# A change to a kernel

A Trainium2 kernel in raw Bass. Each change is traced through the code before it is run; then its result is given, and at the end why.

## The inputs

From the reference program:

~~~python
D_MODEL = 1024
BATCH = 1
SEQ = 512
DEPTH = 2
CHUNK = 64
RMS_EPS = 1e-6
S5_WIDTH = 512
S5_GROUP_CH = 16
S5_GROUPS = S5_WIDTH // S5_GROUP_CH
S5_STATE = 64
ML_HEADS = 4
ML_HEAD_DIM = 128
ML_WIDTH = ML_HEADS * ML_HEAD_DIM
ML_CONV = 4
AB_IN = S5_WIDTH + 3 * ML_WIDTH
AB_OUT = S5_WIDTH + ML_WIDTH
SWA_Q_HEADS = 16
SWA_KV_HEADS = 2
SWA_GROUP = SWA_Q_HEADS // SWA_KV_HEADS
SWA_HEAD_DIM = 64
SWA_WINDOW = 128
SWA_WIN_CHUNKS = SWA_WINDOW // CHUNK
SWA_QKV = (SWA_Q_HEADS + 2 * SWA_KV_HEADS) * SWA_HEAD_DIM
N_REL_BUCKETS = 32
REL_MAX_DIST = 128
D_FF = 2816
FFN_CONV = 3
N_EVEN = (DEPTH + 1) // 2
N_ODD = DEPTH // 2
kernel_name = 'hybrid_s5_mlstm_swa_convffn'
~~~

The reference program's inputs, by name, type and shape:

~~~text
x: float32 [1, 512, 1024]
rel_bias: float32 [32, 16]
norm_mix_g: float32 [2, 1024]
norm_ffn_g: float32 [2, 1024]
norm_final_g: float32 [1024]
ffn_w_up: float32 [2, 1024, 5632]
ffn_conv_w: float32 [2, 3, 2816]
ffn_conv_b: float32 [2, 2816]
ffn_w_down: float32 [2, 2816, 1024]
ab_w_in: float32 [1, 1024, 2048]
s5_log_dt: float32 [1, 32]
s5_a_re: float32 [1, 32, 64]
s5_a_im: float32 [1, 32, 64]
s5_b_re: float32 [1, 32, 64, 16]
s5_b_im: float32 [1, 32, 64, 16]
s5_c_re: float32 [1, 32, 16, 64]
s5_c_im: float32 [1, 32, 16, 64]
s5_d: float32 [1, 512]
s5_w_glu: float32 [1, 512, 512]
ml_conv_w: float32 [1, 4, 512]
ml_conv_b: float32 [1, 512]
ml_w_q: float32 [1, 4, 128, 128]
ml_w_k: float32 [1, 4, 128, 128]
ml_w_gates: float32 [1, 1536, 8]
ml_b_gates: float32 [1, 8]
ml_norm_g: float32 [1, 512]
ab_w_out: float32 [1, 1024, 1024]
swa_w_qkv: float32 [1, 1024, 1280]
swa_b_qkv: float32 [1, 1280]
swa_sinks: float32 [1, 16]
swa_w_o: float32 [1, 1024, 1024]
~~~

## The kernel

This version passes the check below. Parts that the changes do not touch are left out, as marked.

~~~python
from contextlib import ExitStack
import numpy as np
import concourse.bass as bass
from concourse import mybir
P = 128
SEQ = 512
DM = 1024
KB = DM // P
D_FF = 2816
FJ = D_FF // P
HEADS = 4
SB = SEQ // P
GROUPS, GCH, STATE = 32, 16, 64
PAIRS = GROUPS // 2
CH = P // GCH
NCH = SEQ // CH
SUP = 8
# ... lines 18 to 23 stand in the diff
T_DN = [T_UP[0] + 2 * FJ, T_UP[1] + 2 * FJ]
T_QKV = T_DN[0] + 3 * KB
NQKV = 11
T_WO = T_QKV + NQKV
T_END = T_DN[1] + 3 * KB
# ... lines 29 to 31 left out
O_DN = [O_UP[0] + 2 * FJ, O_UP[1] + 2 * FJ]
# ... lines 33 to 35 left out
RAWS, RING = 2, 4
COLS = {}
# ... lines 38 to 44 left out
NCOL = sum(w for _, w in COLS.values())
def used_count(t):
    return t + 1 if t < T_QK else t + 1 - 3
class Steps:
    def __init__(self, sem):
        self.sem, self.n, self.i, self.per = sem, 0, None, 0
    def up(self, ins):
        ins.then_inc(self.sem, 1)
        self.n += 1
    def value(self):
        return self.n if self.i is None else self.i * self.per + self.n
# ... lines 56 to 60 left out
def build(nc, wstream, xT, params, bc, consts, band, outT, u_scratch, y_scratch):
# ... lines 62 to 64 left out
    def sem(name):
        return ctx.enter_context(nc.semaphore(name))
    top = [nc.sbuf_base + (-nc.sbuf_base) % 64]
    def at(name, shape, offset, dt=f32):
        return nc.alloc_sbuf_tensor_at(name, shape, dt, offset=offset)
# ... lines 70 to 78 left out
    xn_at = top[0]
    xhi = sb("xhi", [P, KB, SEQ], f32r)
    xlo = sb("xlo", [P, KB, SEQ], f32r)
    con = sb("con", [P, 2, P])
    ident, tri = con[:, 0, :], con[:, 1, :]
    ones = sb("ones", [P, P])
    mean_w = sb("mean_w", [P, P])
    rstd = sb("rstd", [P, SEQ])
    sq = sb("sq", [P, 2, SEQ])
    ssum_at = top[0]
    ssum = sb("ssum", [P, SEQ])
    prm = sb("prm", [P, NCOL + 1])
    def col(name, j=0, parts=P):
        o = COLS[name][0] + j
        return prm[0:parts, o:o + 1]
    def cols(name, parts=P):
        o, n = COLS[name]
        return prm[0:parts, o:o + n]
    base = top[0]
    end = nc.sbuf_usable_end
    def plan(*items, start=base):
        o, out = start, []
        for name, shape, dt in items:
            out.append(at(name, shape, o, dt))
            o += size(shape)
        assert o <= end, (items[0][0], o - end)
        return out
# ... lines 106 to 111 left out
    F2 = [P, PAIRS, P]
    (fre, fim, gre, gim, m1re, m1im, uc, uperm, xchi, xclo, sigo, xs, ksb) = plan(
        ("fre", F2, f32), ("fim", F2, f32), ("gre", F2, f32), ("gim", F2, f32),
        ("m1re", F2, f32), ("m1im", F2, f32), ("uc", [P, GROUPS, NCH], f32), ("uperm", [P, 4, SEQ], f32),
        ("xchi", [P, 4, SEQ], f32r), ("xclo", [P, 4, SEQ], f32r), ("sigo", [P, 4, SEQ], f32),
        ("xs", [P, 2, PAIRS, NCH + 1], f32), ("ksb", [P, GCH, GROUPS], f32))
    o0 = base + 6 * size(F2) + 3 * 8192
    toep = at("toep", [P, CH, GCH, GROUPS], base + 2 * size(F2))
    xin = at("xin", [P, KB, SEQ], base + 4 * size(F2))
    qT = at("qT", [P, HEADS, SEQ], base + 4 * size(F2))
    kT = at("kT", [P, HEADS, SEQ], base + 5 * size(F2))
    vT = at("vT", [P, HEADS, SEQ], base + 6 * size(F2) + 8192)
    vtok = at("vtok", [P, HEADS, SB, P], base + 6 * size(F2) + 16384)
    yaf = at("yaf", [P, 4, SEQ], base + 6 * size(F2) + 16384)
# ... lines 126 to 134 stand in the diff
    s5x_at = tail + 4096 + 2112 + 4096 + 4096 + 2560
    q_re, q_im = plan(("q_re", [P, SUP, PAIRS], f32), ("q_im", [P, SUP, PAIRS], f32),
                      start=s5x_at)
# ... lines 138 to 145 stand in the diff
    arow = at("arow", [HEADS, SEQ], xn_at + 15 * 2048)
    nmrow = at("nmrow", [HEADS, 2, SEQ], ssum_at - 4096)
    (aq, akd, avT, vwin, bandsb, sbuf2, pbuf, ptb, obuf, st) = plan(
        ("aq", [P, 8, SEQ], f32), ("akd", [P, 2, WIN + SEQ], f32), ("avT", [P, WIN + SEQ], f32),
        ("vwin", [P, NC, P], f32), ("bandsb", [P, 8, P], f32), ("sbuf2", [P, 2, SEQ], f32),
        ("pbuf", [P, 2, SEQ], f32), ("ptb", [P, 2, SEQ], f32), ("obuf", [P, 8, SEQ], f32), ("st", [P, 2, 8, 4], f32))
    assert base + 16384 + 2 * 2304 + 2304 + 4096 + 4096 + 12288 + 16384 + 256 <= h_at
    outb = at("outb", [P, KB, SEQ], base)
    bank = [ctx.enter_context(nc.psum_tensor(f"bank{b}", [P, SEQ], f32)) for b in range(8)]
    raw_in = [sem(f"raw_in{s}") for s in range(RAWS)]
    hi_done, lo_done = sem("hi_done"), sem("lo_done")
    tile_used = sem("tile_used")
    out_freed = sem("out_freed")
    params_in, x_in, band_in = sem("params_in"), sem("x_in"), sem("band_in")
    consts_set = sem("consts_set")
    pads_set = sem("pads_set")
    sq_done, acc_done = sem("sq_done"), sem("acc_done")
    sum_clear = sem("sum_clear")
    mean_done, rstd_done, rms_done = sem("mean_done"), sem("rstd_done"), sem("rms_done")
    h_done = sem("h_done")
    xhi_done, xlo_done = sem("xhi_done"), sem("xlo_done")
    dve_step, act_step, pool_step = sem("dve_step"), sem("act_step"), sem("pool_step")
    conv_done, silu_done, a_done, ahi_done, alo_done = (sem(n) for n in (
        "conv_done", "silu_done", "a_done", "ahi_done", "alo_done"))
    u_saved, u_back = sem("u_saved"), sem("u_back")
    s5_recip, prep_done = sem("s5_recip"), sem("prep_done")
    ybhi_done, oahi_done, oalo_done = sem("ybhi_done"), sem("oahi_done"), sem("oalo_done")
    yahi_done = sem("yahi_done")
    mconv_done, xcf_done, xchi_done, xclo_done = (sem(n) for n in ("mconv_done", "xcf_done", "xchi_done", "xclo_done"))
    o_scaled, sigo_done = sem("o_scaled"), sem("sigo_done")
    dt_done, g_built, f_built, lam_sq = sem("dt_done"), sem("g_built"), sem("f_built"), sem("lam_sq")
    k_ready, k_copied, k_final, toep_clear, toep_built = (sem(n) for n in (
        "k_ready", "k_copied", "k_final", "toep_clear", "toep_built"))
    m1_ready, m1_copied = sem("m1_ready"), sem("m1_copied")
    s5in_ready, s5in_copied, scan_done = sem("s5in_ready"), sem("s5in_copied"), sem("scan_done")
    qk_ready, qk_copied, gates_ready, gates_copied, fsel_ready = (sem(n) for n in (
        "qk_ready", "qk_copied", "gates_ready", "gates_copied", "fsel_ready"))
    absf_done, expf_done, lnf_done, rows_done, sum_rows, emrow_done = (sem(n) for n in (
# ... lines 184 to 200 stand in the diff
    out_done, out_saved = sem("out_done"), sem("out_saved")
    block = ctx.enter_context(nc.Block())
    def wait_tile_used(eng, t):
        if isinstance(t, tuple):
            eng.wait_ge(tile_used, t[1] * t[2] + used_count(t[0]))
# ... lines 206 to 212 left out
    def _(sp):
        pairs_of = wstream.rearrange("(r s) p f -> r s p f", s=RAWS)
        sp.dma_start(con[:, :, :], consts).then_inc(params_in, 16)
        sp.dma_start(prm[:, 0:NCOL], params).then_inc(params_in, 16)
        for k in range(4):
            sp.dma_start(xin[:, 2 * k:2 * k + 2, :], xT[:, 2 * k:2 * k + 2, :]).then_inc(x_in, 16)
        sp.dma_start(bcp[:, :, :], bc).then_inc(params_in, 16)
        for t in range(RAWS):
            sp.dma_start(raw[:, t, :], wstream[t]).then_inc(raw_in[t], 16)
        def load(t, s, need):
            sp.wait_ge(lo_done, need)
            sp.dma_start(raw[:, s, :], wstream[t]).then_inc(raw_in[s], 16)
        def loads(t0, t1):
            with sp.Fori(t0 // 2, t1 // 2) as r:
                need0, need1 = sp.snap(r * 2 - 1), sp.snap(r * 2)
                sp.wait_ge(lo_done, need0)
                sp.dma_start(raw[:, 0, :], pairs_of[r, 0]).then_inc(raw_in[0], 16)
                sp.wait_ge(lo_done, need1)
                sp.dma_start(raw[:, 1, :], pairs_of[r, 1]).then_inc(raw_in[1], 16)
        loads(2, 10)
        sp.wait_ge(out_freed, 4)
        sp.dma_start(u_scratch.rearrange("m p s c -> p m (s c)"), uperm[:, :, :]).then_inc(u_saved, 16)
        sp.wait_ge(u_saved, 16)
        for s in range(CH):
            src = u_scratch.rearrange("m (g i) s c -> i (m g) s c", i=GCH)[:, :, CH - 1 - s, :]
            sp.dma_start(uc[s * GCH:(s + 1) * GCH, :, :], src).then_inc(u_back, 16)
        loads(10, T_QK)
        load(T_QK, 0, T_QK - 1)
        for t in range(T_QK + 1, T_OUT + 3):
            load(t, t % RAWS, t - 1)
        sp.wait_ge(k_final, 1)
        sp.wait_ge(toep_clear, 1)
        for t in range(CH):
# ... lines 246 to 260 stand in the diff
        load(T_OUT + 4, 1, T_OUT + 3)
        loads(T_OUT + 5, T_QKV + 3)
        sp.wait_ge(tile_used, used_count(T_DN[0] + 3 * KB - 1))
        sp.dma_start(bandsb[:, :, :], band).then_inc(band_in, 16)
        loads(T_QKV + 3, T_END)
        for m in range(KB):
            sp.wait_ge(out_done, m + 1)
            sp.dma_start(outT[:, m, :], outb[:, m, :]).then_inc(out_saved, 16)
        sp.wait_ge(out_saved, 16 * KB)
    @block.gpsimd
    def _(pool):
        steps = Steps(pool_step)
        G = nc.gpsimd
        def do(ins):
            steps.up(ins)
        def settle():
            pool.wait_ge(pool_step, steps.value())
        G.memset(ones[:, :], 1.0)
        G.memset(prm[:, NCOL:NCOL + 1], EPS)
        G.memset(mean_w[:, :], 1.0 / DM).then_inc(consts_set, 1)
        G.memset(xpad[:, 0:3], 0.0)
        G.memset(xs[:, :, :, 0:1], 0.0).then_inc(pads_set, 1)
        def sum_squares(first):
            for m in range(KB):
                add_square(KB * first + m, m)
# ... lines 286 to 298 stand in the diff
        T = S[12:16]
        li = cols("aim")
        def tt(o, a, b, op):
            do(G.tensor_tensor(o, a, b, op))
        def ts(o, a, s1, op0, s2=None, op1=ALU.bypass):
# ... lines 304 to 403 left out
        def axpy(dst, co, prev, a, b, shape):
            tt(a, co[0].to_broadcast(shape), prev[0], ALU.mult)
            half = [shape[0], PAIRS] + list(shape[2:])
# ... lines 407 to 433 left out
    def _(act):
        steps = Steps(act_step)
        A = nc.scalar.activation
# ... lines 437 to 441 left out
        def square(src, n, slot, i=0, per=0):
# ... lines 443 to 463 left out
        for t in range(16):
            split_hi(t + RING) if t + RING <= T_OUT else None
            if 4 <= t < 8:
# ... lines 467 to 470 left out
                A(xcf[:, :], cacc[:, :], ACT.Silu).then_inc(xcf_done, 1)
                act.wait_ge(xcf_done, m + 1)
                A(xchi[:, m, :], xcf[:, :], ACT.Copy).then_inc(xchi_done, 1)
            if t >= 12:
                m = t - 12
                act.wait_ge(out_freed, t + 1)
                A(sigo[:, m, :], sigo[:, m, :], ACT.Sigmoid).then_inc(sigo_done, 1)
        for b in range(8):
            act.wait_ge(m1_ready, b + 1)
            dst = (m1re if b < 4 else m1im)[:, 4 * (b % 4):4 * (b % 4) + 4, :]
            A(dst, bank[5 + b % 2][:, :].rearrange("p (j q) -> p j q", q=P), ACT.Copy).then_inc(m1_copied, 1)
        for r in range(2):
            act.wait_ge(s5in_ready, r + 1)
            for k in range(2):
                ins = A(xs[:, r, 8 * k:8 * k + 8, 1:NCH + 1],
                        bank[4 + 2 * r + k][:, :].rearrange("p (j c) -> p j c", c=NCH), ACT.Copy)
            ins.then_inc(s5in_copied, 1)
        split_hi(T_QK + RING)
        for hd in range(HEADS):
            act.wait_ge(vtok_ready, hd + 1)
            A(vtok[:, hd, :, :], bank[6 + hd % 2][:, :].rearrange("p (s v) -> p s v", v=P),
              ACT.Copy).then_inc(vtok_copied, 1)
        act.wait_ge(fsel_ready, 1)
        A(lf[:, :], bank[5][0:HEADS, :], ACT.Abs).then_inc(absf_done, 1)
        act.wait_ge(absf_done, 1)
        A(lf[:, :], lf[:, :], ACT.Exp, scale=-1.0).then_inc(expf_done, 1)
# ... lines 497 to 525 stand in the diff
            act.wait_ge(gelu_done, m + 1)
            A(xhi[:, m, :], uperm[:, m, :], ACT.Copy).then_inc(gahi_done, 1)
        for m in range(4):
            act.wait_ge(glu_ready, m + 1)
            A(gsig[:, m, :], bank[m][:, :], ACT.Sigmoid).then_inc(glusig_done, 1)
        split_hi(T_GLU + RING)
        split_hi(T_GLU + 1 + RING)
        for m in range(4):
            act.wait_ge(out_freed, O_GLU + m + 1)
            A(xhi[:, m, :], yaf[:, m, :], ACT.Copy).then_inc(yahi_done, 1)
# ... lines 536 to 540 left out
        def mlp(l):
            t0, d0 = T_UP[l], T_DN[l]
            with act.Fori(0, FJ // 2) as i:
                for jj in range(2):
# ... lines 545 to 547 left out
                    A(sbuf[:, :], cbuf[:, :], ACT.Silu).then_inc(silu_done, 1)
                    split_hi(t0 + 2 * jj + 1 + RING, i, 4)
                    act.wait_ge(a_done, i * 2 + (j + 1))
                    A(ahi[:, i * 2 + jj, :], abuf[:, :], ACT.Copy).then_inc(ahi_done, 1)
# ... lines 552 to 577 left out
        for w in range(2 * NC + 2):
# ... lines 579 to 590 left out
            if w >= 2:
# ... lines 592 to 594 left out
                A(obuf[:, 4 * kv:4 * kv + 4, WIN * c:WIN * (c + 1)],
                  bank[7][:, 0:4 * WIN].rearrange("p (j q) -> p j q", q=WIN), ACT.Copy).then_inc(ao_copied, 1)
        act.wait_ge(ao_copied, 2 * NC)
        for m in range(KB):
            A(xhi[:, m, :], obuf[:, m, :], ACT.Copy).then_inc(oahi_done, 1)
# ... lines 600 to 605 left out
    def _(dve):
        steps = Steps(dve_step)
        V = nc.vector
        def settle():
            dve.wait_ge(dve_step, steps.value())
        def split_lo(t, i=0, per=0):
            dve.wait_ge(hi_done, i * per + (t + 1))
            V.tensor_tensor(wlo[:, t % RING, :], raw[:, t % RAWS, :], whi[:, t % RING, :].bitcast(f32),
                            ALU.subtract).then_inc(lo_done, 1)
        def operand_lo(src, g, n, k):
            for m in range(KB):
                dve.wait_ge(xhi_done, KB * k + m + 1)
                V.scalar_tensor_tensor(out=xlo[:, m, :], in0=src[:, m, :], scalar=col(g, m),
                                       in1=xhi[:, m, :].bitcast(f32), op0=ALU.mult,
                                       op1=ALU.subtract).then_inc(xlo_done, 1)
            row_factor(n)
        def row_factor(n):
            dve.wait_ge(rms_done, n + 1)
            V.reciprocal(rstd[:, :], rstd[:, :]).then_inc(rstd_done, 1)
            dve.wait_ge(rstd_done, n + 1)
        dve.wait_ge(params_in, 48)
        dve.wait_ge(x_in, 64)
        for m in range(KB):
            dve.wait_ge(xhi_done, m + 1)
            V.scalar_tensor_tensor(out=xlo[:, m, :], in0=xin[:, m, :], scalar=col("g_mix0", m),
                                   in1=xhi[:, m, :].bitcast(f32), op0=ALU.mult,
# ... lines 632 to 637 stand in the diff
            wait_tile_used(dve, t)
            if t + RING <= T_OUT:
                split_lo(t + RING)
            src = bank[t % 4]
            m = t % 4
            if t < 4:
                V.tensor_tensor(uperm[:, m, :].rearrange("p (s c) -> p c s", s=CH),
                                src[:, :].rearrange("p (c s) -> p c s", s=CH),
                                rstd[:, :].rearrange("p (c s) -> p c s", s=CH), ALU.mult).then_inc(out_freed, 1)
            elif t < 8:
                V.tensor_tensor(xpad[:, 3:], src[:, :], rstd[:, :], ALU.mult).then_inc(out_freed, 1)
                dve.wait_ge(out_freed, t + 1)
                if m:
                    dve.wait_ge(xcf_done, m)
                steps.up(V.tensor_scalar(cacc[:, :], xpad[:, 3:], col("mlw", 4 * m + 3), col("mlb", m),
                                         ALU.mult, ALU.add))
                for w in (2, 1, 0):
                    settle()
                    ins = V.scalar_tensor_tensor(out=cacc[:, :], in0=xpad[:, w:w + SEQ],
                                                 scalar=col("mlw", 4 * m + w), in1=cacc[:, :],
                                                 op0=ALU.mult, op1=ALU.add)
                    if w:
                        steps.up(ins)
                ins.then_inc(mconv_done, 1)
                dve.wait_ge(xchi_done, m + 1)
                V.tensor_tensor(xclo[:, m, :], xcf[:, :], xchi[:, m, :].bitcast(f32),
                                ALU.subtract).then_inc(xclo_done, 1)
            elif t < 12:
                if m == 0:
                    dve.wait_ge(u_saved, 16)
                V.tensor_tensor(vT[:, m, :], src[:, :], rstd[:, :], ALU.mult).then_inc(out_freed, 1)
            else:
                V.tensor_tensor(sigo[:, m, :], src[:, :], rstd[:, :], ALU.mult).then_inc(out_freed, 1)
# ... lines 671 to 689 stand in the diff
        split_lo(T_QK + RING)
        dve.wait_ge(gates_ready, 1)
        V.tensor_scalar(g8[:, :], bank[4][0:8, :], col("bgate", 0, 8), None, ALU.add).then_inc(gates_copied, 1)
        dve.wait_ge(lnf_done, 1)
        steps.up(V.scalar_tensor_tensor(out=lf[:, :], in0=bank[5][0:HEADS, :], scalar=0.0, in1=lf[:, :],
                                        op0=ALU.min, op1=ALU.subtract))
        settle()
        steps.up(V.tensor_tensor_scan(fcum[:, :], ones[0:HEADS, 0:1].to_broadcast([HEADS, SEQ]), lf[:, :], 0.0,
                                      ALU.mult, ALU.add))
        settle()
        steps.up(V.tensor_tensor(arow[:, :], g8[0:HEADS, :], fcum[:, :], ALU.subtract))
        settle()
        steps.up(V.tensor_tensor_scan(lf[:, :], arow[:, :], arow[:, :], 0.0, ALU.max, ALU.max))
        settle()
        V.tensor_tensor(nmrow[:, 1, :], lf[:, :], fcum[:, :], ALU.add).then_inc(sum_rows, 1)
        V.tensor_scalar(nmrow[:, 0, :], lf[:, :], -1.0, None, ALU.mult).then_inc(rows_done, 1)
# ... lines 706 to 760 stand in the diff
                            ALU.subtract).then_inc(galo_done, 1)
        for m in range(4):
            dve.wait_ge(glusig_done, m + 1)
            V.tensor_tensor(yaf[:, m, :].rearrange("p (c s) -> p c s", s=CH),
                            uperm[:, m, :].rearrange("p (s c) -> p c s", s=CH),
                            gsig[:, m, :].rearrange("p (s c) -> p c s", s=CH), ALU.mult).then_inc(out_freed, 1)
        split_lo(T_GLU + RING)
        split_lo(T_GLU + 1 + RING)
        for m in range(4):
            dve.wait_ge(yahi_done, m + 1)
            V.tensor_tensor(xlo[:, m, :], yaf[:, m, :], xhi[:, m, :].bitcast(f32),
                            ALU.subtract).then_inc(ya_done, 1)
        def residual(t0, o0):
            for m in range(KB):
                wait_tile_used(dve, t0 + m)
                split_lo(t0 + m + RING)
                V.tensor_tensor(h[:, m, :], h[:, m, :], bank[(o0 + m) % 4][:, :], ALU.add).then_inc(out_freed, 1)
# ... lines 778 to 836 left out
        for m in range(NQKV):
            wait_tile_used(dve, T_QKV + m)
            split_lo(T_QKV + m + RING)
            dst = aq[:, m, :] if m < 8 else akd[:, m - 8, WIN:] if m < 10 else avT[:, WIN:]
# ... lines 841 to 881 left out
        for m in range(KB):
            dve.wait_ge(oahi_done, m + 1)
            V.tensor_tensor(xlo[:, m, :], obuf[:, m, :], xhi[:, m, :].bitcast(f32),
                            ALU.subtract).then_inc(oalo_done, 1)
# ... lines 886 to 893 left out
    def _(pe):
        MM = nc.tensor.matmul
        def block3(dst, slot, b, rhi, rlo, start, stop):
# ... lines 897 to 899 left out
            return MM(dst, wl, rhi, start=False, stop=stop)
        def product(t, o, i=0, per=0):
            pe.wait_ge(lo_done, i * per + (t + 1))
            if o >= 4:
                pe.wait_ge(out_freed, i * per + (o - 3))
            for b in range(KB):
                ins = block3(bank[o % 4][:, :], t % RING, b, xhi[:, b, :], xlo[:, b, :], b == 0, b == KB - 1)
            ins.then_inc(tile_used, 1)
        def mean(n):
            pe.wait_ge(acc_done, KB * (n + 1))
            MM(bank[7][:, :], mean_w[:, :], ssum[:, :], start=True, stop=True).then_inc(mean_done, 1)
        def transpose(dst, src, k):
            return nc.tensor.transpose(dst, src, ident[0:k, 0:k])
# ... lines 913 to 930 stand in the diff
            for k in range(4):
                ins = transpose(bank[5 + b % 2][:, k * P:(k + 1) * P],
# ... lines 933 to 943 stand in the diff
            ins.then_inc(s5in_ready, 1)
        pe.wait_ge(lo_done, T_QK + 1)
        pe.wait_ge(xclo_done, HEADS)
        for b in range(8):
# ... lines 948 to 951 left out
        for hd in range(HEADS):
            if hd >= 2:
                pe.wait_ge(vtok_copied, hd - 1)
            for s in range(SB):
                ins = transpose(bank[6 + hd % 2][:, s * P:(s + 1) * P], vT[:, hd, s * P:(s + 1) * P], P)
            ins.then_inc(vtok_ready, 1)
        pe.wait_ge(out_freed, O_QK + 8)
        for k in range(12):
            ins = MM(bank[4][0:8, :], cols("wg")[:, 8 * k:8 * k + 8], (qT, kT, vT)[k % 3][:, k // 3, :],
                     start=k == 0, stop=k == 11)
# ... lines 962 to 1019 stand in the diff
            pe.wait_ge(lo_done, t + 1)
            for b in range(4):
                ins = block3(bank[m][:, :], t % RING, 4 * (m % 2) + b, xhi[:, b, :], xlo[:, b, :], b == 0, b == 3)
            ins.then_inc(glu_ready, 1)
        pe.wait_ge(ya_done, 4)
        pe.wait_ge(yb_done, HEADS)
        for m in range(KB):
            product(T_OUT + m, O_OUT + m)
        def mlp(l):
            mean(1 + 2 * l)
# ... lines 1030 to 1033 left out
            with pe.Fori(0, 2) as i:
                for m in range(4):
                    pe.wait_ge(out_freed, i * 4 + (O_DN[l] + m - 3))
                    for part in range(3):
# ... lines 1038 to 1040 left out
                        for k in ks:
                            if k == 0 or k == FJ - 2:
                                pe.wait_ge(alo_done, FJ * (l + 1) - (2 if k == 0 else 0))
                            ins = block3(bank[(O_DN[l] + m) % 4][:, :], t % RING, k - ks[0], ahi[:, k, :],
                                         alo[:, k, :], k == 0, k == FJ - 1)
                        ins.then_inc(tile_used, 1)
# ... lines 1047 to 1052 left out
        for b in range(2):
            for k in range(4):
                c = 4 * b + k
                ins = transpose(bank[4 + b][:, k * P:(k + 1) * P], avT[:, c * WIN:c * WIN + P], P)
            ins.then_inc(vwin_ready, 1)
        pe.wait_ge(vwin_copied, 2)
        for w in range(2 * NC + 2):
            if w < 2 * NC:
# ... lines 1061 to 1063 left out
                for j in range(4):
                    for hf in range(2):
                        r = slice(AHD * hf, AHD * hf + AHD)
                        ins = MM(bank[4 + w % 2][r, j * P:(j + 1) * P],
# ... lines 1068 to 1070 left out
            if 1 <= w <= 2 * NC:
# ... lines 1072 to 1075 left out
                for j in range(4):
                    ins = transpose(bank[6][:, j * P:(j + 1) * P], pbuf[:, v % 2, j * P:(j + 1) * P], P)
                ins.then_inc(apt_ready, 1)
            if w >= 2:
# ... lines 1080 to 1085 left out
                for hf in range(2):
                    ins = MM(bank[7][AHD * hf:AHD * hf + AHD, 0:4 * WIN], vwin[:, c, AHD * kv:AHD * kv + AHD],
# ... lines 1088 to 1108 left out
def kernel(**inputs):
# ... lines 1110 to 1119 left out
    def mlp(l):
        up = _tiles(a["ffn_w_up"][l])
# ... lines 1122 to 1140 left out
    def pairs(v):
        v = v.reshape((PAIRS, P) + v.shape[2:])
        return np.moveaxis(v, 0, 1)
    prm = np.zeros((P, NCOL), f32)
# ... lines 1145 to 1165 left out
    put("aim", pairs(a["s5_a_im"][0]))
    put("wg", a["ml_w_gates"][0].reshape(12, P, 8).transpose(1, 0, 2).reshape(P, 96))
    bc = np.stack([pairs(a["s5_b_re"][0]), pairs(a["s5_b_im"][0]),
                   pairs(a["s5_c_re"][0].transpose(0, 2, 1)), pairs(a["s5_c_im"][0].transpose(0, 2, 1))], axis=1)
    bc = np.ascontiguousarray(bc.reshape(P, 4, PAIRS * GCH))
    consts = np.stack([np.eye(P, dtype=f32), np.triu(np.ones((P, P), f32))], axis=1)
    band = a["rel_bias"][_bucket()]
    band = band.transpose(2, 0, 1).reshape(QH // 2, 2 * WIN, 2 * WIN).transpose(1, 0, 2)
    xT = a["x"][0].T.reshape(KB, P, SEQ).transpose(1, 0, 2)
    nc = bacc.Bacc("TRN2", target_bir_lowering=False, num_devices=1)
    dt = mybir.dt.float32
    arrays = {"wstream": wstream, "xT": xT, "params": prm, "bc": bc, "consts": consts, "band": band}
    arrays = {k: np.ascontiguousarray(v) for k, v in arrays.items()}
# ... lines 1179 to 1185 stand in the diff
    return np.ascontiguousarray(out.transpose(2, 1, 0).reshape(1, SEQ, DM))
~~~

## The check

Each version is built for the chip and then run in the instruction-level simulator with its race detector on. The run must end, and the outputs must be finite and agree with the reference within bounds. A version can fail by a data race, a semaphore race, a deadlock, NaN or inf, wrong values, a read of memory that it has not written, or a refusal by the build. The simulator fills memory that was never written with NaN and refuses most reads of bytes that still belong to an earlier tile. The race detector takes semaphore waits and drains, with what follows from them, as order. Queue order serves between TensorE's matmuls and transposes, except in the row-tile case below; on another engine it does not order a compute instruction's write after an earlier compute instruction's read, whatever the distance. It also counts as data races, when nothing orders them, two engines on one PSUM bank and 32-partition quadrant, reads included; two matmuls from different row tiles of one tiling mode into one bank and quadrant; and two Pool instructions in which different Q7 cores both read or both write the same 16 partitions, the cores being counted from each operand's start partition. A wait on an engine's compute instruction covers its earlier compute instructions. Most reads of SBUF or PSUM bytes last written under another tensor's name are refused, padding included.

## Change 1, to the kernel above

~~~diff
--- before.py
+++ after.py
@@ -18,6 +18,9 @@
 QH, AHD, WIN = 16, 64, 64
 NC = SEQ // WIN
 EPS = 1e-6
+DEN_SCALE = EPS * P / DM
+NUM_BANK = (6, 0, 6, 6)
+Y_AFTER = ((), (), (0, 1), (2, 3))
 EXPM_LOG = 10
 T_IN, T_QK, T_GLU, T_OUT = 0, 16, 17, 19
 T_UP = [27, 114]
@@ -126,9 +129,8 @@
     ysb = at("ysb", [P, GROUPS, NCH], base + 6 * size(F2) + 24576)
     gsig = at("gsig", [P, 4, SEQ], base + 6 * size(F2) + 24576)
     tail = base + 6 * size(F2) + 6 * 8192 + size([P, 2, PAIRS, NCH + 1]) + 2048
-    nmb, emb, ebuf, wbuf, hb, h2 = plan(
-        ("nmb", [P, SEQ], f32), ("emb", [P, SEQ], f32), ("ebuf", [P, 2, SEQ], f32),
-        ("wbuf", [P, 2, SEQ], f32), ("hb", [P, SEQ], f32), ("h2", [P, SEQ], f32), start=tail)
+    ebuf, wbuf, hb = plan(
+        ("ebuf", [P, SB, SEQ], f32), ("wbuf", [P, 2, SEQ], f32), ("hb", [P, 2, SEQ], f32), start=tail)
     bcp, xpad, cacc, xcf, ptmp, sm = plan(
         ("bcp", [P, 4, PAIRS * GCH], f32), ("xpad", [P, 3 + SEQ], f32), ("cacc", [P, SEQ], f32),
         ("xcf", [P, SEQ], f32), ("ptmp", [P, 4, 256], f32), ("sm", [P, 40, PAIRS], f32), start=tail)
@@ -138,8 +140,10 @@
     keep_at = s5x_at + 1024
     acol, = plan(("acol", [P, SB, HEADS], f32), start=keep_at)
     qk2, aj2 = plan(("qk2", [P, 2 * PAIRS, SUP], f32), ("aj2", [P, 2 * PAIRS, SUP], f32), start=ssum_at)
-    st1 = at("st1", [P, 2 * PAIRS, 64], xn_at)
-    st2 = at("st2", [P, 2 * PAIRS, 64], xn_at + 4 * 4 * SEQ * 2)
+    st1 = at("st1", [P, 2 * PAIRS, SUP], xn_at)
+    st2 = at("st2", [P, 2 * PAIRS, SUP], xn_at + 8 * 2048)
+    hsq = at("hsq", [P, SEQ], xn_at + 2048)
+    dsq = at("dsq", [P, 2, SEQ], xn_at + 2 * 2048)
     g8 = at("g8", [8, SEQ], xn_at + 6 * 2048)
     lf = at("lf", [HEADS, SEQ], xn_at + 7 * 2048)
     fcum = at("fcum", [HEADS, SEQ], xn_at + 14 * 2048)
@@ -184,17 +188,15 @@
         "absf_done", "expf_done", "lnf_done", "rows_done", "sum_rows", "emrow_done"))
     acol_ready, acol_copied, vtok_ready, vtok_copied = (sem(n) for n in (
         "acol_ready", "acol_copied", "vtok_ready", "vtok_copied"))
-    nmb_ready, nmb_copied, emb_ready, emb_copied = (sem(n) for n in (
-        "nmb_ready", "nmb_copied", "emb_ready", "emb_copied"))
-    earg_done, e_done, sc_ready, w_done, w_used = (sem(n) for n in (
-        "earg_done", "e_done", "sc_ready", "w_done", "w_used"))
-    hh_done, hsq_done, hms_ready, hms_read, yb_done = (sem(n) for n in (
-        "hh_done", "hsq_done", "hms_ready", "hms_read", "yb_done"))
+    nmb_ready, emb_ready, e_done, sc_ready, w_done, w_used = (sem(n) for n in (
+        "nmb_ready", "emb_ready", "e_done", "sc_ready", "w_done", "w_used"))
+    hsq_done, dsq_done, num_gated, floor_done, hms_ready, hms_added, hfac_done, yb_done = (sem(n) for n in (
+        "hsq_done", "dsq_done", "num_gated", "floor_done", "hms_ready", "hms_added", "hfac_done", "yb_done"))
     y_ready, y_copied, y_saved, y_back, gelu_done = (sem(n) for n in (
         "y_ready", "y_copied", "y_saved", "y_back", "gelu_done"))
     gahi_done, galo_done, glu_ready, glusig_done, ya_done = (sem(n) for n in (
         "gahi_done", "galo_done", "glu_ready", "glusig_done", "ya_done"))
-    x_back, den_abs = sem("x_back"), sem("den_abs")
+    x_back = sem("x_back")
     qkv_done, vwin_ready, vwin_copied = sem("qkv_done"), sem("vwin_ready"), sem("vwin_copied")
     asc_ready, asc_done, aexp_done, anorm_done, apt_ready, apt_copied, ao_ready, ao_copied = (sem(n) for n in (
         "asc_ready", "asc_done", "aexp_done", "anorm_done", "apt_ready", "apt_copied", "ao_ready", "ao_copied"))
@@ -246,15 +248,15 @@
             sp.dma_start(toep[(CH - 1 - t) * GCH:P, t, :, :],
                          ksb[0:(t + 1) * GCH, :, :]).then_inc(toep_built, 16)
         load(T_OUT + 3, 0, T_OUT + 2)
-        sp.wait_ge(y_copied, 4)
-        sp.dma_start(y_scratch.rearrange("s i g c -> (s i) (g c)"),
-                     ysb[:, :, :].rearrange("p g c -> p (g c)")).then_inc(y_saved, 16)
-        sp.wait_ge(y_saved, 16)
-        for m in range(4):
-            for g in range(8):
-                src = y_scratch.rearrange("s i g c -> i g s c")[:, 8 * m + g, :, :]
-                dst = uperm[g * GCH:(g + 1) * GCH, m, :].rearrange("p (s c) -> p s c", s=CH)
-                sp.dma_start(dst, src).then_inc(y_back, 16)
+        for half in range(2):
+            sp.wait_ge(y_copied, 2 * half + 2)
+            for s in range(CH):
+                sp.dma_start(y_scratch.rearrange("g i s c -> s i g c")[s, :, 16 * half:16 * half + 16, :],
+                             ysb[s * GCH:(s + 1) * GCH, 16 * half:16 * half + 16, :]).then_inc(y_saved, 16)
+            sp.wait_ge(y_saved, 16 * CH * (half + 1))
+            for m in (2 * half, 2 * half + 1):
+                sp.dma_start(uperm[:, m, :], y_scratch.rearrange("(m g) i s c -> m (g i) (s c)", g=8)[m]
+                             ).then_inc(y_back, 16)
         sp.wait_ge(yb_done, HEADS)
         sp.wait_ge(galo_done, 4)
         sp.dma_start(h[:, :, :], xT).then_inc(x_back, 16)
@@ -286,13 +288,11 @@
         def add_square(n, m):
             pool.wait_ge(sq_done, n + 1)
             if m == 0:
-                if n:
-                    pool.wait_ge(mean_done, n // KB)
+                pool.wait_ge(mean_done, n // KB)
                 G.tensor_copy(ssum[:, :], sq[:, m % 2, :]).then_inc(acc_done, 1)
             else:
                 pool.wait_ge(acc_done, n)
                 G.tensor_tensor(ssum[:, :], ssum[:, :], sq[:, m % 2, :], ALU.add).then_inc(acc_done, 1)
-        sum_squares(0)
         pool.wait_ge(params_in, 48)
         S = [sm[:, j, :] for j in range(40)]
         lr, zr, zi, wr, wi, pr, pi, mr, mi, den, cr, ci = S[:12]
@@ -497,29 +497,50 @@
         act.wait_ge(expf_done, 1)
         A(lf[:, :], lf[:, :], ACT.Ln, bias=1.0).then_inc(lnf_done, 1)
         act.wait_ge(sum_rows, 1)
-        A(nmrow[:, 1, :], nmrow[:, 1, :], ACT.Exp, scale=-1.0).then_inc(emrow_done, 1)
-        for hd in range(HEADS):
+        A(nmrow[:, 1, :], nmrow[:, 1, :], ACT.Exp, scale=-2.0).then_inc(emrow_done, 1)
+        act.wait_ge(prep_done, 1)
+        act.wait_ge(k_final, 1)
+        def decay(hd, s):
             act.wait_ge(nmb_ready, hd + 1)
             if hd:
-                act.wait_ge(earg_done, SB * hd)
-            A(nmb[:, :], bank[7][:, :], ACT.Copy).then_inc(nmb_copied, 1)
-            for s in range(SB):
-                n = SEQ - P * s
-                act.wait_ge(earg_done, SB * hd + s + 1)
-                A(ebuf[:, s % 2, 0:n], ebuf[:, s % 2, 0:n], ACT.Exp).then_inc(e_done, 1)
+                act.wait_ge(w_done, SB * (hd - 1) + s + 1)
+            A(ebuf[:, s, P * s:], bank[2][:, P * s:], ACT.Exp, bias=acol[:, s, hd:hd + 1]).then_inc(e_done, 1)
+        def head_squares(hd):
             act.wait_ge(w_used, SB * (hd + 1))
-            A(h2[:, :], bank[7][:, :], ACT.Abs).then_inc(den_abs, 1)
-            act.wait_ge(hh_done, hd + 1)
-            A(h2[:, :], hb[:, :], ACT.Square).then_inc(hsq_done, 1)
-            act.wait_ge(hms_ready, hd + 1)
-            A(h2[:, :], bank[0][:, :], ACT.Sqrt, bias=prm[:, NCOL:NCOL + 1], scale=float(DM // P)).then_inc(hms_read, 1)
+            if hd:
+                act.wait_ge(hms_ready, hd)
+            A(hsq[:, :], bank[NUM_BANK[hd]][:, :], ACT.Square).then_inc(hsq_done, 1)
+            if hd >= 2:
+                act.wait_ge(yb_done, hd - 1)
+            A(dsq[:, hd % 2, :], bank[NUM_BANK[hd] + 1][:, :], ACT.Square, scale=DEN_SCALE ** 0.5).then_inc(dsq_done, 1)
+        def head_factor(hd):
+            act.wait_ge(hms_added, hd + 1)
+            steps.up(A(dsq[:, hd % 2, :], dsq[:, hd % 2, :], ACT.Ln, scale=float(DM // P)))
+            act.wait_ge(act_step, steps.value())
+            A(dsq[:, hd % 2, :], dsq[:, hd % 2, :], ACT.Exp, scale=-0.5).then_inc(hfac_done, 1)
+        def head_hi(hd):
             act.wait_ge(o_scaled, hd + 1)
-            A(xhi[:, 4 + hd, :], hb[:, :], ACT.Copy).then_inc(ybhi_done, 1)
-        for n, q in enumerate((1, 2, 3, 0)):
-            act.wait_ge(y_ready, n + 1)
+            A(xhi[:, 4 + hd, :], hb[:, hd % 2, :], ACT.Copy).then_inc(ybhi_done, 1)
+        def s5_output(q):
+            act.wait_ge(y_ready, q + 1)
             A(ysb[:, 16 * (q // 2) + q % 2:16 * (q // 2) + 16:2, :],
-              bank[q][:, :].rearrange("p (g c) -> p g c", c=NCH), ACT.Copy).then_inc(y_copied, 1)
-        act.wait_ge(y_back, 16 * 32)
+              bank[q % 2][:, :].rearrange("p (g c) -> p g c", c=NCH), ACT.Copy).then_inc(y_copied, 1)
+        act.wait_ge(acol_copied, 1)
+        for s in range(SB):
+            decay(0, s)
+        for hd in range(HEADS):
+            if hd + 1 < HEADS:
+                decay(hd + 1, 0)
+                decay(hd + 1, 1)
+            head_squares(hd)
+            for q in Y_AFTER[hd]:
+                s5_output(q)
+            if hd + 1 < HEADS:
+                decay(hd + 1, 2)
+                decay(hd + 1, 3)
+            head_factor(hd)
+            head_hi(hd)
+        act.wait_ge(y_back, 16 * 4)
         for m in range(4):
             A(uperm[:, m, :], uperm[:, m, :], ACT.Gelu_apprx_tanh).then_inc(gelu_done, 1)
         for m in range(4):
@@ -632,6 +653,13 @@
                                    op1=ALU.subtract).then_inc(xlo_done, 1)
         for t in range(RING):
             split_lo(t)
+        for m in range(KB):
+            dve.wait_ge(sq_done, m + 1)
+            if m:
+                dve.wait_ge(acc_done, m)
+                V.tensor_tensor(ssum[:, :], ssum[:, :], sq[:, m % 2, :], ALU.add).then_inc(acc_done, 1)
+            else:
+                V.tensor_copy(ssum[:, :], sq[:, 0, :]).then_inc(acc_done, 1)
         row_factor(0)
         dve.wait_ge(pads_set, 1)
         for t in range(16):
@@ -671,19 +699,6 @@
             if t == 5:
                 dve.wait_ge(lam_sq, 1)
                 V.reciprocal(sm[:, 9, :], sm[:, 9, :]).then_inc(s5_recip, 1)
-        dve.wait_ge(k_ready, 1)
-        by_pair = ksb[:, :, :].rearrange("p i (j f) -> p f i j", f=2)
-        for f in range(2):
-            V.tensor_copy(by_pair[:, f], bank[(4, 7)[f]][:, 0:PAIRS * GCH].rearrange("p (j i) -> p i j", i=GCH)
-                          ).then_inc(k_copied, 1)
-        skip = cacc[0:GCH, :].rearrange("p (i g) -> p i g", i=GCH)
-        steps.up(V.tensor_tensor(skip, ident[0:GCH, 0:GCH].unsqueeze(2).to_broadcast([GCH, GCH, GROUPS]),
-                                 cols("ddiag", GCH).unsqueeze(1).to_broadcast([GCH, GCH, GROUPS]), ALU.mult))
-        dve.wait_ge(k_copied, 2)
-        settle()
-        V.tensor_tensor(ksb[0:GCH, :, :], ksb[0:GCH, :, :], skip, ALU.add).then_inc(k_final, 1)
-        dve.wait_ge(m1_ready, 8)
-        V.memset(toep[:, :, :, :], 0.0).then_inc(toep_clear, 1)
         for b in range(8):
             dve.wait_ge(qk_ready, b + 1)
             V.tensor_copy((qT if b < 4 else kT)[:, b % 4, :], bank[b % 4][:, :]).then_inc(out_freed, 1)
@@ -706,55 +721,72 @@
         dve.wait_ge(acol_ready, 1)
         V.tensor_copy(acol[:, :, :], bank[4][:, 0:SB * HEADS].rearrange("p (s h) -> p s h", h=HEADS)
                       ).then_inc(acol_copied, 1)
-        dve.wait_ge(prep_done, 1)
-        dve.wait_ge(acol_copied, 1)
+        dve.wait_ge(k_ready, 1)
+        by_pair = ksb[:, :, :].rearrange("p i (j f) -> p f i j", f=2)
+        for f in range(2):
+            V.tensor_copy(by_pair[:, f], bank[(6, 7)[f]][:, 0:PAIRS * GCH].rearrange("p (j i) -> p i j", i=GCH)
+                          ).then_inc(k_copied, 1)
+        dve.wait_ge(xcf_done, HEADS)
+        skip = cacc[0:GCH, :].rearrange("p (i g) -> p i g", i=GCH)
+        steps.up(V.tensor_tensor(skip, ident[0:GCH, 0:GCH].unsqueeze(2).to_broadcast([GCH, GCH, GROUPS]),
+                                 cols("ddiag", GCH).unsqueeze(1).to_broadcast([GCH, GCH, GROUPS]), ALU.mult))
+        dve.wait_ge(k_copied, 2)
+        settle()
+        V.tensor_tensor(ksb[0:GCH, :, :], ksb[0:GCH, :, :], skip, ALU.add).then_inc(k_final, 1)
+        def weights(k):
+            hd, s = k // SB, k % SB
+            dve.wait_ge(e_done, k + 1)
+            diag = ebuf[:, s, P * s:P * (s + 1)]
+            steps.up(V.scalar_tensor_tensor(out=diag, in0=diag, scalar=1.0, in1=tri, op0=ALU.min, op1=ALU.mult))
+            settle()
+            dve.wait_ge(sc_ready, k + 1)
+            if k >= 2:
+                dve.wait_ge(w_used, k - 1)
+            V.scalar_tensor_tensor(out=wbuf[:, k % 2, 0:SEQ - P * s], in0=bank[4 + k % 2][:, 0:SEQ - P * s],
+                                   scalar=float(P) ** -0.5, in1=ebuf[:, s, P * s:],
+                                   op0=ALU.mult, op1=ALU.mult).then_inc(w_done, 1)
+        def head_gate(hd):
+            dve.wait_ge(w_used, SB * (hd + 1))
+            V.tensor_tensor(hb[:, hd % 2, :], bank[NUM_BANK[hd]][:, :], sigo[:, hd, :], ALU.mult).then_inc(num_gated, 1)
+            dve.wait_ge(emb_ready, hd + 1)
+            dve.wait_ge(dsq_done, hd + 1)
+            V.scalar_tensor_tensor(out=dsq[:, hd % 2, :], in0=bank[3][:, :], scalar=DEN_SCALE,
+                                   in1=dsq[:, hd % 2, :], op0=ALU.mult, op1=ALU.max).then_inc(floor_done, 1)
+        def head_sum(hd):
+            dve.wait_ge(hms_ready, hd + 1)
+            dve.wait_ge(floor_done, hd + 1)
+            V.tensor_tensor(dsq[:, hd % 2, :], dsq[:, hd % 2, :], bank[3][:, :], ALU.add).then_inc(hms_added, 1)
+        def head_scale(hd):
+            dve.wait_ge(num_gated, hd + 1)
+            dve.wait_ge(hfac_done, hd + 1)
+            V.tensor_tensor(hb[:, hd % 2, :], hb[:, hd % 2, :], dsq[:, hd % 2, :], ALU.mult).then_inc(o_scaled, 1)
+        def head_lo(hd):
+            dve.wait_ge(ybhi_done, hd + 1)
+            V.tensor_tensor(xlo[:, 4 + hd, :], hb[:, hd % 2, :], xhi[:, 4 + hd, :].bitcast(f32),
+                            ALU.subtract).then_inc(yb_done, 1)
+        for m in range(HEADS):
+            dve.wait_ge(sigo_done, m + 1)
+            steps.up(V.tensor_scalar(sigo[:, m, :], sigo[:, m, :], col("mlg", m), None, ALU.mult))
+        settle()
+        weights(0)
         for hd in range(HEADS):
-            dve.wait_ge(emb_ready, hd + 1)
-            V.tensor_copy(emb[:, :], bank[6][:, :]).then_inc(emb_copied, 1)
-            dve.wait_ge(nmb_copied, hd + 1)
-            def exp_argument(s):
-                n = SEQ - P * s
-                if s >= 2 or hd:
-                    dve.wait_ge(w_done, SB * hd + s - 1)
-                V.tensor_scalar(ebuf[:, s % 2, 0:n], nmb[:, P * s:], acol[:, s, hd:hd + 1], 0.0,
-                                ALU.add, ALU.min).then_inc(earg_done, 1)
-            exp_argument(0)
-            exp_argument(1)
-            for s in range(SB):
-                k = SB * hd + s
-                n = SEQ - P * s
-                dve.wait_ge(sc_ready, k + 1)
-                dve.wait_ge(e_done, k + 1)
-                if k >= 2:
-                    dve.wait_ge(w_used, k - 1)
-                steps.up(V.scalar_tensor_tensor(out=wbuf[:, k % 2, 0:n], in0=bank[4 + k % 2][:, 0:n],
-                                                scalar=float(P) ** -0.5, in1=ebuf[:, s % 2, 0:n],
-                                                op0=ALU.mult, op1=ALU.mult))
-                settle()
-                V.tensor_tensor(wbuf[:, k % 2, 0:P], wbuf[:, k % 2, 0:P], tri, ALU.mult).then_inc(w_done, 1)
-                if s + 2 < SB:
-                    exp_argument(s + 2)
-            dve.wait_ge(w_used, SB * (hd + 1))
-            dve.wait_ge(emb_copied, hd + 1)
-            dve.wait_ge(den_abs, hd + 1)
-            steps.up(V.tensor_tensor(h2[:, :], h2[:, :], emb[:, :], ALU.max))
-            settle()
-            steps.up(V.reciprocal(h2[:, :], h2[:, :]))
-            settle()
-            V.tensor_tensor(hb[:, :], bank[6][:, :], h2[:, :], ALU.mult).then_inc(hh_done, 1)
-            dve.wait_ge(hms_ready, hd + 1)
-            dve.wait_ge(hms_read, hd + 1)
-            steps.up(V.reciprocal(h2[:, :], h2[:, :]))
-            settle()
-            dve.wait_ge(hh_done, hd + 1)
-            steps.up(V.tensor_tensor(hb[:, :], hb[:, :], h2[:, :], ALU.mult))
-            settle()
-            dve.wait_ge(sigo_done, HEADS)
-            V.scalar_tensor_tensor(out=hb[:, :], in0=hb[:, :], scalar=col("mlg", hd), in1=sigo[:, hd, :],
-                                   op0=ALU.mult, op1=ALU.mult).then_inc(o_scaled, 1)
-            dve.wait_ge(ybhi_done, hd + 1)
-            V.tensor_tensor(xlo[:, 4 + hd, :], hb[:, :], xhi[:, 4 + hd, :].bitcast(f32),
-                            ALU.subtract).then_inc(yb_done, 1)
+            weights(SB * hd + 1)
+            if hd == 0:
+                V.memset(toep[:, :, :, :], 0.0).then_inc(toep_clear, 1)
+            weights(SB * hd + 2)
+            if hd:
+                head_sum(hd - 1)
+            weights(SB * hd + 3)
+            if hd:
+                head_scale(hd - 1)
+            if hd + 1 < HEADS:
+                weights(SB * (hd + 1))
+            if hd:
+                head_lo(hd - 1)
+            head_gate(hd)
+        head_sum(HEADS - 1)
+        head_scale(HEADS - 1)
+        head_lo(HEADS - 1)
         for m in range(4):
             dve.wait_ge(gahi_done, m + 1)
             V.tensor_tensor(xlo[:, m, :], uperm[:, m, :], xhi[:, m, :].bitcast(f32),
@@ -913,18 +945,11 @@
         pe.wait_ge(params_in, 48)
         pe.wait_ge(consts_set, 1)
         pe.wait_ge(xlo_done, KB)
-        product(0, 0)
-        mean(0)
-        for t in range(1, 16):
+        for t in range(16):
             product(t, t)
+            if t == 2:
+                mean(0)
         pe.wait_ge(g_built, 1)
-        for g in range(GROUPS):
-            r = slice(STATE * (g % 2), STATE * (g % 2) + STATE)
-            j = g // 2
-            dst = bank[(4, 7)[g % 2]][:, j * GCH:(j + 1) * GCH]
-            MM(dst, gre[r, j, :], bcp[r, 2, j * GCH:(j + 1) * GCH], start=True, stop=False)
-            ins = MM(dst, gim[r, j, :], bcp[r, 3, j * GCH:(j + 1) * GCH], start=False, stop=True)
-        ins.then_inc(k_ready, 1)
         for b in range(8):
             if b >= 2:
                 pe.wait_ge(m1_copied, b - 1)
@@ -933,11 +958,10 @@
                                 (gre if b < 4 else gim)[:, 4 * (b % 4) + k, :], P)
             ins.then_inc(m1_ready, 1)
         pe.wait_ge(m1_copied, 8)
-        pe.wait_ge(k_copied, 2)
         pe.wait_ge(u_back, 16 * CH)
         pe.wait_ge(rstd_done, 1)
         for r, m1 in enumerate((m1re, m1im)):
-            for g in range(GROUPS):
+            for g in list(range(0, GROUPS, 2)) + list(range(1, GROUPS, 2)):
                 p0, j = STATE * (g % 2), g // 2
                 ins = MM(bank[4 + 2 * r + j // 8][p0:p0 + STATE, (j % 8) * NCH:(j % 8 + 1) * NCH],
                          m1[:, j, p0:p0 + STATE], uc[:, g, :], start=True, stop=True)
@@ -962,58 +986,78 @@
         ins.then_inc(gates_ready, 1)
         pe.wait_ge(gates_copied, 1)
         MM(bank[5][0:HEADS, :], ident[0:8, HEADS:8], g8[:, :], start=True, stop=True).then_inc(fsel_ready, 1)
+        pe.wait_ge(vtok_copied, HEADS)
+        for f in range(2):
+            r = slice(STATE * f, STATE * f + STATE)
+            for j in range(PAIRS):
+                dst = bank[(6, 7)[f]][:, j * GCH:(j + 1) * GCH]
+                MM(dst, gre[r, j, :], bcp[r, 2, j * GCH:(j + 1) * GCH], start=True, stop=False)
+                ins = MM(dst, gim[r, j, :], bcp[r, 3, j * GCH:(j + 1) * GCH], start=False, stop=True)
+        ins.then_inc(k_ready, 1)
         pe.wait_ge(rows_done, 1)
         for s in range(SB):
             ins = transpose(bank[4][:, s * HEADS:(s + 1) * HEADS], arow[:, s * P:(s + 1) * P], HEADS)
         ins.then_inc(acol_ready, 1)
-        pe.wait_ge(vtok_copied, HEADS)
-        pe.wait_ge(emrow_done, 1)
-        pe.wait_ge(acol_copied, 1)
+        def broadcast_row(hd, row):
+            pick = ident[0:HEADS, hd:hd + 1].to_broadcast([HEADS, P])
+            if row == 0:
+                pe.wait_ge(e_done, SB * hd) if hd else None
+            else:
+                pe.wait_ge(hms_added, hd) if hd else None
+            MM(bank[2 + row][:, :], pick, nmrow[:, row, :], start=True, stop=True).then_inc(
+                (nmb_ready, emb_ready)[row], 1)
         def head_scores(k):
             hd, s = k // SB, k % SB
             if k >= 2:
                 pe.wait_ge(w_done, k - 1)
             MM(bank[4 + k % 2][:, 0:SEQ - P * s], kT[:, hd, s * P:(s + 1) * P], qT[:, hd, s * P:],
                start=True, stop=True).then_inc(sc_ready, 1)
+        def mean_square(hd):
+            pe.wait_ge(hsq_done, hd + 1)
+            pe.wait_ge(floor_done, hd + 1)
+            MM(bank[3][:, :], mean_w[:, :], hsq[:, :], start=True, stop=True).then_inc(hms_ready, 1)
+        def s5_output(q):
+            pe.wait_ge(toep_built, 16 * CH)
+            if q >= 2:
+                pe.wait_ge(y_copied, q - 1)
+            pairs = range(8 * (q // 2), 8 * (q // 2) + 8)
+            r = slice(STATE * (q % 2), STATE * (q % 2) + STATE)
+            dst = {j: bank[q % 2][:, (j % 8) * NCH:(j % 8 + 1) * NCH] for j in pairs}
+            for j in pairs:
+                g = 2 * j + q % 2
+                MM(dst[j], toep[:, :, :, g].rearrange("p s i -> p (s i)"), uc[:, g, :], start=True, stop=False)
+            pe.wait_ge(scan_done, 1)
+            for j in pairs:
+                MM(dst[j], fre[r, j, :], xs[r, 0, j, 0:NCH], start=False, stop=False)
+                ins = MM(dst[j], fim[r, j, :], xs[r, 1, j, 0:NCH], start=False, stop=True)
+            ins.then_inc(y_ready, 1)
+        broadcast_row(0, 0)
+        pe.wait_ge(k_copied, 2)
+        head_scores(0)
+        head_scores(1)
+        pe.wait_ge(emrow_done, 1)
         for hd in range(HEADS):
-            if hd:
-                pe.wait_ge(hh_done, hd)
-            pick = ident[0:HEADS, hd:hd + 1].to_broadcast([HEADS, P])
-            MM(bank[7][:, :], pick, nmrow[:, 0, :], start=True, stop=True).then_inc(nmb_ready, 1)
-            MM(bank[6][:, :], pick, nmrow[:, 1, :], start=True, stop=True).then_inc(emb_ready, 1)
-            if hd:
-                pe.wait_ge(hsq_done, hd)
-                if hd >= 2:
-                    pe.wait_ge(hms_read, hd - 1)
-                MM(bank[0][:, :], mean_w[:, :], h2[:, :], start=True, stop=True).then_inc(hms_ready, 1)
-            head_scores(SB * hd)
             for s in range(SB):
                 k = SB * hd + s
-                if s + 1 < SB:
-                    head_scores(k + 1)
+                before = (0, 0, 1, 3)[hd]
+                if s == 0 and before:
+                    pe.wait_ge(num_gated, before)
+                    pe.wait_ge(dsq_done, before)
                 pe.wait_ge(w_done, k + 1)
-                if s == 0:
-                    pe.wait_ge(nmb_copied, hd + 1)
-                    pe.wait_ge(emb_copied, hd + 1)
                 w = wbuf[:, k % 2, 0:SEQ - P * s]
-                MM(bank[6][:, P * s:], vtok[:, hd, s, :], w, start=s == 0, stop=s == SB - 1)
-                MM(bank[7][:, P * s:], ones[:, :], w, start=s == 0, stop=s == SB - 1).then_inc(w_used, 1)
-        pe.wait_ge(hsq_done, HEADS)
-        pe.wait_ge(hms_read, HEADS - 1)
-        MM(bank[0][:, :], mean_w[:, :], h2[:, :], start=True, stop=True).then_inc(hms_ready, 1)
-        pe.wait_ge(toep_built, 16 * CH)
-        pe.wait_ge(scan_done, 1)
-        for q in (1, 2, 3, 0):
-            if q == 0:
-                pe.wait_ge(hms_read, HEADS)
-            for j in range(8 * (q // 2), 8 * (q // 2) + 8):
-                g = 2 * j + q % 2
-                r = slice(STATE * (g % 2), STATE * (g % 2) + STATE)
-                dst = bank[q][:, (j % 8) * NCH:(j % 8 + 1) * NCH]
-                MM(dst, toep[:, :, :, g].rearrange("p s i -> p (s i)"), uc[:, g, :], start=True, stop=False)
-                MM(dst, fre[r, j, :], xs[r, 0, j, 0:NCH], start=False, stop=False)
-                ins = MM(dst, fim[r, j, :], xs[r, 1, j, 0:NCH], start=False, stop=True)
-            ins.then_inc(y_ready, 1)
+                MM(bank[NUM_BANK[hd]][:, P * s:], vtok[:, hd, s, :], w, start=s == 0, stop=s == SB - 1)
+                MM(bank[NUM_BANK[hd] + 1][:, P * s:], ones[:, :], w, start=s == 0, stop=s == SB - 1).then_inc(w_used, 1)
+                if k + 2 < SB * HEADS:
+                    head_scores(k + 2)
+                if s == 0 and hd:
+                    mean_square(hd - 1)
+                if s == 2:
+                    if hd + 1 < HEADS:
+                        broadcast_row(hd + 1, 0)
+                    broadcast_row(hd, 1)
+            for q in Y_AFTER[hd]:
+                s5_output(q)
+        mean_square(HEADS - 1)
         pe.wait_ge(galo_done, 4)
         for m in range(4):
             t = T_GLU + m // 2
@@ -1179,7 +1223,7 @@
     aps = {k: nc.dram_tensor(k, v.shape, dt, kind="ExternalInput").ap() for k, v in arrays.items()}
     outT = nc.dram_tensor("outT", (P, KB, SEQ), dt, kind="ExternalOutput").ap()
     u_scratch = nc.dram_tensor("u_scratch", (4, P, CH, NCH), dt, kind="Internal").ap()
-    y_scratch = nc.dram_tensor("y_scratch", (CH, GCH, GROUPS, NCH), dt, kind="Internal").ap()
+    y_scratch = nc.dram_tensor("y_scratch", (GROUPS, GCH, CH, NCH), dt, kind="Internal").ap()
     build(nc, **aps, outT=outT, u_scratch=u_scratch, y_scratch=y_scratch)
     r = run_bass_kernel_spmd(nc, [arrays], core_ids=[0])
     out = r.results[0]["outT"]
~~~

### Trace

1. The hunks in order.
- Constants: `DEN_SCALE`, `NUM_BANK = (6,0,6,6)`, `Y_AFTER`.
- SBUF tail: `ebuf` [P,4,512], `wbuf`, `hb` [P,2,512]; `nmb`, `emb`, `h2` removed.
- `st1`/`st2` shrink; new `hsq`, `dsq` inside the `xn_at` region.
- Semaphores renamed or added; `den_abs` removed.
- SP: the y round trip is done in two halves, counts on `y_saved` and `y_back`.
- Pool: `add_square` waits `mean_done` whenever m == 0; `sum_squares(0)` removed.
- ACT: `decay`, `head_squares`, `head_factor`, `head_hi`, `s5_output`; banks 0 to 3, 6, 7.
- DVE: first sum of squares moves here.
- DVE: the k copy and the `toep` memset move later; the k banks become 6 and 7.
- DVE: `weights`, `head_gate`, `head_sum`, `head_scale`, `head_lo`.
- PE: `mean(0)` after t == 2; the k matmuls move; `k_copied` wait removed; g reordered; new head loop and `s5_output`.
- `y_scratch` becomes (GROUPS, GCH, CH, NCH).

2. Space. The tail takes 8192+4096+4096 = 16384 bytes, and `s5x_at` = tail + 4096+2112+4096+4096+2560 = tail + 16960, so it fits. `st1` is 32×8×4 = 1024 bytes at `xn_at`. `hsq` spans 2048 to 4096, `dsq` 4096 to 8192, `g8` starts at 12288. `xhi[:, 4+hd]` starts at 8192. No new overlap. The lines that slice `st1`/`st2` are left out.

3. PE `s5_output`, accumulation flags. For q = 0, `dst[j]` is bank 0, columns 64j to 64j+63, j = 0..7. The `toep` operand has 8×16 = 128 columns, so each output covers all 128 partitions. The first loop issues eight matmuls, each `start=True, stop=False`, into one bank. Do eight groups stay open together? The Trainium skill, "PSUM — Partial Sum Buffer", states that a first matmul clears the written-bits over the whole 2 KiB bank on the quadrants it writes, leaving data alone. It also states that a matmul without the flag overwrites where the bit is clear.
- j = 0: clears bank 0, sets columns 0 to 63.
- j = 1: clears again, sets 64 to 127; columns 0 to 63 are now clear.
- j = 7: clears, sets 448 to 511; columns 0 to 447 are clear.

The second loop runs `MM(dst[j], fre[r, j, :], xs[r, 0, j, 0:NCH], start=False, ...)`. For j = 0..6 the bit is clear, so the `fre` product replaces the `toep`·`uc` term, and `fim` adds onto it. Only j = 7 keeps three terms. The removed code closed each group's three matmuls before the next `start=True`. Across q = 0..3, 28 of 32 groups lose the within-chunk term, skip term included. By these bits the values stay finite. This is a fault on every schedule.

4. First sum of squares. DVE waits `sq_done >= m+1` and `acc_done >= m`, ending with `acc_done` = 8, which `mean(0)` needs. `mean(0)` follows product 2; products 0 to 2 need only `lo_done` 1 to 3, given by the `split_lo` loop before the sums. Product 4 needs `out_freed` 1, which follows `row_factor(0)` and so `mean(0)`. No cycle in the printed lines. Pool's later `tensor_copy` into `ssum` waits `mean_done >= 1`.

5. The k matmuls in banks 6 and 7. PE waits `vtok_copied >= 4` first. ACT's `s5in` copies precede those copies on ACT and are covered. Each group closes before the next opens. f = 0 and f = 1 use different row tiles and different banks. DVE reads after `k_ready`; PE rewrites bank 6 after `k_copied >= 2`. `gre`/`gim` alias `toep`; the memset follows DVE's `k_ready` wait, which covers the transposes too.

6. Removed `pe.wait_ge(acol_copied, 1)`. `head_scores(0)` writes bank 4, which DVE reads for `acol`. That copy precedes the k copies on DVE, and PE waits `k_copied >= 2`. Bank 5's last DVE read is covered the same way, and ACT's `Abs` through `lnf_done`. Closed by `pe.wait_ge(k_copied, 2)`.

7. `ebuf` over `bcp`, `cacc`, `xcf`, `ptmp`; `wbuf` and `hb` over `ptmp` and `sm`. ACT waits `prep_done` and `k_final` before `decay`. `k_final` follows `k_ready`, so PE's reads of `bcp` are finished. DVE reaches `wbuf` through `e_done`. `decay` writes `ebuf[:, s, P*s:]`, the range `weights` reads. Rewrite for head hd waits `w_done >= 4(hd-1)+s+1`.

8. Bank 2. `broadcast_row(hd+1, 0)` waits `e_done >= 4(hd+1)`, all of head hd's reads. At hd = 0, s = 2 that is 4, from the opening loop. At hd = 1 it is 8; `decay(1,2)` and `decay(1,3)` follow `head_squares(0)`, which needs only `w_used` 4. The first write follows the q/k copies through `out_freed >= O_QK + 8`.

9. Bank 3. `broadcast_row(hd,1)` waits `hms_added >= hd`. `mean_square` waits `floor_done`. `head_sum` waits `hms_ready`. In the head code only PE and DVE use it, and they alternate.

10. The numerator bank. ACT's `Square` of `bank[NUM_BANK[hd]]` waits `w_used >= 4(hd+1)`. DVE's `head_gate` reads the same bank after the same wait. Does either wait on the other? `head_gate(0)` follows `weights(4)`, which waits `e_done >= 5`, from `decay(1,0)`; that precedes `head_squares(0)` on ACT, so it does not cover the Square. ACT runs `decay(1,1)` with `w_done >= 2` and then waits `w_used` and nothing of `num_gated`. `dve.wait_ge(dsq_done, hd+1)` stands after the read of the bank. `weights(4)` also needs `sc_ready >= 5`, a PE count. So ACT and DVE both read bank 6, all quadrants, with no order between them. The check counts two engines on one bank and quadrant as a race, reads included; the Trainium skill, "PSUM — Partial Sum Buffer", lists ScalarE read against VectorE read as a collision. The same holds for hd = 1 on bank 0 and for hd = 3 on bank 6. The removed code had ACT on bank 7 and DVE on bank 6.

11. Deadlock in the head loop. PE at hd = 1, s = 0: `w_done` 5 comes from `weights(4)`; `mean_square(0)` needs `floor_done` 1 from `head_gate(0)`, which needs `emb_ready` 1 and `dsq_done` 1, both available. `s5_output` needs `toep_built`, which needs `toep_clear` from hd = 0 on DVE. ACT's `s5_output(0)` follows `head_squares(2)`, and PE issues q = 0, 1 after head 2's loop. At hd = 3, s = 0 PE needs `num_gated` 3 and `w_done` 13; `decay(3,0)` precedes. No cycle appears.

12. y round trip. `y_saved` waits 128 and 256, each the full count issued. `y_back` totals 64, as ACT waits. Shapes agree: [16,16,64] per save, [128,512] per load.

13. Exponent. The `min` with 0 is gone from the argument, so `Exp` above the diagonal can exceed 1 before the `min` with 1.0. Overflow needs an argument near 88, which the printed lines do not settle.

14. Weighing. Two certain faults stand. The unordered reads of bank 6 by ACT and DVE occur at head 0, before `s5_output` runs, and depend on missing waits, not on timing. The overwritten `toep` term of step 3 comes later, in `s5_output`. The race is met first, so the forecast is a data race on PSUM bank 6, with step 3's fault behind it.

Verdict before the run: it fails with a data race (chance of passing: 2 in 100).

### Result

The version failed with a data race.

~~~text
PsumBankConflict: PSUM bank conflict (core 0): Activation READ(bank6) and the earlier DVE READ(bank6) both use PSUM bank 6, partitions 0-31, and nothing orders them: the earlier instruction is DVE instruction #111 and engine Activation is only synchronized with DVE instructions through #108.
Prior Instruction I-2191 : DVE TensorTensor wait:S[w_used]>=4 out=[dt.float32@hb_93_set:[[1024, 128], [1, 512]]] in=[dt.float32@bank6_set:[[512, 128], [1, 512]], dt.float32@sigo_79_set:[[2048, 128], [1, 512]]] op=AluOpType.mult  update:S[num_gated]++1
Current Instruction I-1160 : ACT Activation wait:S[w_used]>=4 out=[dt.float32@hsq_107_set:[[512, 128], [1, 512]]] in=[dt.float32@bank6_set:[[512, 128], [1, 512]], 0, 1, 0] func=ActivationFunctionType.Square  update:S[hsq_done]++1
~~~

## Trying a fix

Step 10: ACT's `Square` into `hsq` and DVE's `num_gated` multiply, both behind `w_used` >= 4, read bank 6; DVE #111 lies past the #108 ACT knows. DVE must wait `hsq_done` at every head. Step 3's lost `toep` terms need each group closed before another `start=True`.

~~~diff
--- before.py
+++ after.py
@@ -748,4 +748,5 @@
         def head_gate(hd):
             dve.wait_ge(w_used, SB * (hd + 1))
+            dve.wait_ge(hsq_done, hd + 1)
             V.tensor_tensor(hb[:, hd % 2, :], bank[NUM_BANK[hd]][:, :], sigo[:, hd, :], ALU.mult).then_inc(num_gated, 1)
             dve.wait_ge(emb_ready, hd + 1)
@@ -1024,9 +1025,8 @@
             r = slice(STATE * (q % 2), STATE * (q % 2) + STATE)
             dst = {j: bank[q % 2][:, (j % 8) * NCH:(j % 8 + 1) * NCH] for j in pairs}
+            pe.wait_ge(scan_done, 1)
             for j in pairs:
                 g = 2 * j + q % 2
                 MM(dst[j], toep[:, :, :, g].rearrange("p s i -> p (s i)"), uc[:, g, :], start=True, stop=False)
-            pe.wait_ge(scan_done, 1)
-            for j in pairs:
                 MM(dst[j], fre[r, j, :], xs[r, 0, j, 0:NCH], start=False, stop=False)
                 ins = MM(dst[j], fim[r, j, :], xs[r, 1, j, 0:NCH], start=False, stop=True)
~~~

ACT's `Square` now precedes the DVE read at every head. No cycle appears: `head_gate` already waited for the later `dsq_done`, and `head_squares(hd)` never needs `num_gated` of its own head. Each `dst[j]` gets its three terms before the next clear; waiting `scan_done` first adds no dependency, as q = 0 needed it anyway. What remains is a second fault the race hid, in the left-out `st1`/`st2` lines or in the numerics of `Ln` and `Exp`. Chance of passing: 84 in 100.

The patched version passed the check.

The run bears out the missing order; the patched version was not run on a chip. That `toep` terms were lost rests on the code and the rule, since no run had that fault without the race. The patch cures both. The wait of DVE on `hsq_done` is one possible order, not a must: ACT waiting for `num_gated` before its `Square` would order the two reads as well. The patch gives up issuing q = 0's `toep` products before `scan_done`, so "adds no dependency" was false for those products. Neither hunk was tested alone. Closing each group is one cure: one `start=True` per bank would also do by the rule. The forecast's `st1`/`st2` doubt was a guess at left-out lines.

## Why change 1 failed

Two engines on one PSUM bank and quadrant need an order, reads included: the check's rule, which the Trainium skill, "PSUM — Partial Sum Buffer", supports. Before the change ACT's `Abs` read bank 7 and DVE read bank 6. By that page, a chip raises `PSUM_COLLISION` and mostly returns wrong read data if the reads overlap in time.

The second rule is that no group may still have terms to add when another group's `start=True`, in the same bank and quadrant, clears its bits.

The trace in hindsight. Step 10 decided the reported race. It lists heads 0, 1 and 3; head 2 on bank 6 is equally unordered. Step 3 holds too by the page's rule, though its fault was never run on its own. Step 1 is false in giving the new ACT code "banks 0 to 3, 6, 7": it reads banks 0, 1, 2, 6 and 7, and in the head code DVE alone reads bank 3, as step 9 says. Step 7 is false in "`ebuf` over `bcp`, `cacc`, `xcf`, `ptmp`; `wbuf` and `hb` over `ptmp` and `sm`". `ebuf` spans bytes 0 to 8192 of `tail`: `bcp`, `xpad` and most of `cacc`. By the `s5x_at` sum, `xcf` starts at 8256 and `ptmp` at 10304, both under `wbuf`, with `ptmp` from 12288 on under `hb`; `sm` starts at 14400, under `hb` alone. Step 2's "No new overlap" is false as written: `hsq` lies on `xhi[:, 1]` and `dsq` on `xhi[:, 2]` and `xhi[:, 3]`. ACT rewrites those blocks only after `head_hi(3)`, which waits for the last use of `dsq`, and through it of `hsq`. Steps 2 and 8 rested on left-out lines (`st1`/`st2` slices, `O_QK`). The patched version keeps the unclamped `Exp` argument, so step 13's doubt closes for these inputs in the simulator.

To carry over. When a change gives one PSUM bank and quadrant a ScalarE reader and a VectorE reader, check that one read is ordered after the other's completion, by a direct wait or through a chain of waits. A shared wait on the producing matmul orders both after TensorE but not against each other. When it splits a loop of accumulation groups in one bank, check that no other group's `start=True` on the same quadrants falls between a group's first and last matmul.
